# A change to a kernel

A Trainium2 kernel in Tile. Each change is traced through the code before it is run; then its result is given, and at the end why.

## The inputs

From the reference program:

~~~python
D_MODEL = 1024
BATCH = 1
SEQ = 512
DEPTH = 2
N_MIXERS = 2
EPS = 1e-6
LRU_WIDTH = 1280
LRU_BLOCKS = 10
LRU_BLOCK_W = LRU_WIDTH // LRU_BLOCKS
LRU_CONV = 4
LRU_C = 8.0
N_HEADS = 16
HEAD_DIM = 64
N_KV = 4
GROUP = N_HEADS // N_KV
N_BRANCH = 3
CMP_BLOCK = 32
CMP_STRIDE = 16
CMP_HIDDEN = 256
SEL_BLOCK = 64
N_SELECT = 8
WINDOW = 512
Q_BLOCK = 64
FORCED_BONUS = 1e4
NEG = -1e30
Q_COLS = N_HEADS * HEAD_DIM
KV_COLS = 2 * N_KV * HEAD_DIM
NSA_IN = Q_COLS + N_BRANCH * KV_COLS + N_BRANCH * N_HEADS
D_FF = 3072
FFN_CONV = 3
kernel_name = "hybrid_rglru_nsa_convffn"
_drawn_inputs = setup_inputs
def setup_inputs(seed: int = 0) -> dict:
    key = jax.random.key(seed)
    ks = iter(jax.random.split(key, 32))
    n_a = len(range(0, DEPTH, N_MIXERS))
    n_b = len(range(1, DEPTH, N_MIXERS))
    def nrm(shape, scale):
        return jax.random.normal(next(ks), shape, jnp.float32) * scale
    def gain(shape):
        return 1.0 + nrm(shape, 0.05)
    x = nrm((BATCH, SEQ, D_MODEL), 1.0)
    lru_norm_g = gain((n_a, D_MODEL))
    lru_w_in = nrm((n_a, D_MODEL, 2 * LRU_WIDTH), D_MODEL ** -0.5)
    lru_conv_w = nrm((n_a, LRU_CONV, LRU_WIDTH), LRU_CONV ** -0.5)
    lru_conv_b = nrm((n_a, LRU_WIDTH), 0.02)
    lru_gate_w = nrm((n_a, 2, LRU_BLOCKS, LRU_BLOCK_W, LRU_BLOCK_W), LRU_BLOCK_W ** -0.5)
    lru_gate_b = nrm((n_a, 2, LRU_WIDTH), 0.1)
    a_c = jax.random.uniform(next(ks), (n_a, LRU_WIDTH), jnp.float32, 0.9, 0.999)
    s = a_c ** (1.0 / LRU_C)
    lru_a_param = jnp.log(s) - jnp.log1p(-s)
    lru_w_out = nrm((n_a, LRU_WIDTH, D_MODEL), LRU_WIDTH ** -0.5)
    nsa_norm_g = gain((n_b, D_MODEL))
    nsa_w_in = nrm((n_b, D_MODEL, NSA_IN), D_MODEL ** -0.5)
    nsa_cmp_pos = nrm((n_b, 2, CMP_BLOCK, HEAD_DIM), 0.1)
    nsa_cmp_w1 = nrm((n_b, 2, CMP_BLOCK * HEAD_DIM, CMP_HIDDEN), (CMP_BLOCK * HEAD_DIM) ** -0.5)
    nsa_cmp_b1 = nrm((n_b, 2, CMP_HIDDEN), 0.02)
    nsa_cmp_w2 = nrm((n_b, 2, CMP_HIDDEN, HEAD_DIM), CMP_HIDDEN ** -0.5)
    nsa_w_out = nrm((n_b, Q_COLS, D_MODEL), Q_COLS ** -0.5)
    ffn_norm_g = gain((DEPTH, D_MODEL))
    ffn_w_in = nrm((DEPTH, D_MODEL, 2 * D_FF), D_MODEL ** -0.5)
    ffn_conv_w = nrm((DEPTH, FFN_CONV, D_FF), FFN_CONV ** -0.5)
    ffn_conv_b = nrm((DEPTH, D_FF), 0.02)
    ffn_w_out = nrm((DEPTH, D_FF, D_MODEL), D_FF ** -0.5)
    final_norm_g = gain((D_MODEL,))
    return {"x": x, "lru_norm_g": lru_norm_g, "lru_w_in": lru_w_in, "lru_conv_w": lru_conv_w,
            "lru_conv_b": lru_conv_b, "lru_gate_w": lru_gate_w, "lru_gate_b": lru_gate_b,
            "lru_a_param": lru_a_param, "lru_w_out": lru_w_out, "nsa_norm_g": nsa_norm_g,
            "nsa_w_in": nsa_w_in, "nsa_cmp_pos": nsa_cmp_pos, "nsa_cmp_w1": nsa_cmp_w1,
            "nsa_cmp_b1": nsa_cmp_b1, "nsa_cmp_w2": nsa_cmp_w2, "nsa_w_out": nsa_w_out,
            "ffn_norm_g": ffn_norm_g, "ffn_w_in": ffn_w_in, "ffn_conv_w": ffn_conv_w,
            "ffn_conv_b": ffn_conv_b, "ffn_w_out": ffn_w_out, "final_norm_g": final_norm_g}
def setup_inputs(seed=0):
    import zlib
    import numpy as np
    out = dict(_drawn_inputs(seed))
    spreads = {}
    factors = {'lru_gate_b': 3.014, 'nsa_norm_g': 2.73, 'nsa_cmp_b1': 8.0, 'ffn_conv_b': 3.863}
    for name, (base, spread) in spreads.items():
        noise = np.random.default_rng([zlib.crc32(name.encode()), seed]).standard_normal(out[name].shape)
        drawn = base * np.exp(spread * noise) if base else spread * noise
        out[name] = __import__('jax').numpy.asarray(drawn.astype(out[name].dtype))
    for name, factor in factors.items():
        out[name] = (out[name] * factor).astype(out[name].dtype)
    return out
~~~

## The kernel

This version passes the check below. Parts that the changes do not touch are left out, as marked.

~~~python
from contextlib import ExitStack
import numpy as np
import concourse.bass as bass
import concourse.bacc as bacc
import concourse.tile as tile
from concourse import mybir
from concourse.bass_utils import run_bass_kernel_spmd
F32 = mybir.dt.float32
F32R = mybir.dt.float32r
AF = mybir.ActivationFunctionType
ALU = mybir.AluOpType
AX = mybir.AxisListType
NEG = -1e30
NT = 512
KD = 8
NB = 10
NF = 24
DMA = 3
NP = 10
ORD = (3, 0, 2, 1)
BASE = 10
HP = 100
KA, DEF = 8, 5
FILL = ((-.1, .2), (.2, .5), (.66, .8), (.8, 1.), (1., 1.18), (1.18, 1.36), (1.36, 1.54), (1.68, 1.8),
        (1.8, 2.), (2., 2.25), (2.66, 2.8)) + ((2.3, 2.45), (2.45, 2.6)) + tuple(
            (2.8 + .19 * m, 2.99 + .19 * m) for m in range(6))
SLOPE = [2.0 ** (-0.5 * (h + 1)) for h in range(16)]
P_LRUG, P_NSAG, P_FFNG, P_FING = 0, 8, 16, 32
P_CW, P_CB, P_GB, P_AP = 40, 80, 90, 110
P_FW, P_FB = 120, 264
P_B1, P_POS = 312, 316
P_END = 380
C_ID, C_D, C_DC, C_SC, C_ROW, C_ONE, C_SL = 0, 128, 640, 768, 776, 777, 778
C_END = 794
def constants():
    c = np.zeros((128, C_END), np.float32)
    p = np.arange(128)[:, None]
    c[:, C_ID:C_ID + 128] = np.eye(128)
    d = np.arange(512)[None] - 384 - p
    c[:, C_D:C_D + 512] = np.where(d <= 0, d, NEG)
    for i in range(4):
        t = 128 * i + p
        j = np.arange(32)[None]
        dd = np.where((16 * j + 31 <= t) & (j < 31), 16 * j + 15.5 - t, NEG)
        c[:, C_DC + 32 * i:C_DC + 32 * i + 32] = dd
# ... lines 46 to 48 left out
    c[:, C_ROW] = np.arange(128) >= 31
    c[:, C_ONE] = 1.0
    c[:, C_SL:C_SL + 16] = SLOPE
    return c
class Trunk:
    def __init__(self, ctx, tc, a, stages):
        self.ctx, self.tc, self.a, self.stages = ctx, tc, a, stages
        self.nc = tc.nc
        nc = self.nc
        self.T, self.V, self.S, self.G = nc.tensor, nc.vector, nc.scalar, nc.gpsimd
        ep = lambda **k: ctx.enter_context(tc.tile_pool(**k))
        self.cp = ep(name="cp", bufs=1)
        self.wp = ep(name="wp", bufs=2)
        self.np_ = ep(name="np", bufs=2)
    def plan(self):
        a, w = self.a, []
        nsa = (0, 0)
        if "lru" in self.stages:
            gw = lambda n: (a["lru_gate"][n], 256, True)
            for n in range(NB):
                w.append((a["lru_in"][n], 1024, True))
                w.append((a["lru_in"][NB + n], 1024, True))
                if n > 0:
                    w.append(gw(n - 1))
            oa = [(a["lru_oa"][m], 128 * KA, True) for m in range(KD)]
            ob = [(a["lru_ob"][m], 128 * (NB - KA), True) for m in range(KD)]
            w += [gw(NB - 1)] + oa[:DEF] + ob[:DEF]
            for m in range(DEF, KD):
                w += [oa[m], ob[m]]
        for l in range(2):
            if l == 1 and "nsa" in self.stages:
                n0 = len(w)
                w += self.nsa_plan()
                nsa = (n0, len(w) + DMA)
            if f"ffn{l}" in self.stages:
                for f in range(NF):
                    w.append((a["ffn_in"][l, f], 1024, True))
                    w.append((a["ffn_in"][l, NF + f], 1024, True))
                for m in range(KD):
                    for c in range(3):
                        w.append((a["ffn_out"][l, m, c], 1024, True))
        self.ws, self.wi, self.wd, self.wsp = w, 0, 0, 0
        self.wraw, self.wt = {}, {}
        self.wx_in = lambda i: not nsa[0] <= i < nsa[1]
        self.spl = 2
    def wtile(self, i, dt, name):
        if i % 3 == 2 and self.wx_in(i):
            return self.wx.tile([128, 1024], dt, name=name + "x")
        return self.wp.tile([128, 1024], dt, name=name)
    def _dma(self, i):
        src, n, sp = self.ws[i]
        raw = self.wtile(i, F32, "wraw")
        self.nc.sync.dma_start(raw[:, :n], src)
        self.wraw[i] = raw
    def _split(self, i):
        src, n, sp = self.ws[i]
        raw = self.wraw.pop(i)
        hi = self.wtile(i, F32R, "whi")
        lo = self.wtile(i, F32R, "wlo")
        self.S.activation(hi[:, :n], raw[:, :n], AF.Copy)
        self.V.tensor_sub(lo[:, :n], raw[:, :n], hi[:, :n].bitcast(F32))
        self.wt[i] = (hi, lo)
    def w(self):
        i = self.wi
        self.wi += 1
        while self.wd < min(i + DMA, len(self.ws)):
            self._dma(self.wd)
            self.wd += 1
        while self.wsp < min(i + 1 + self.spl, len(self.ws)):
            with self.tc.high_priority(offset=HP):
                self._split(self.wsp)
            self.wsp += 1
        return self.wt.pop(i)
    def mm3(self, ps, wh, wl, xh, xl, first, last):
        mm = self.T.matmul
        mm(ps, wh, xh, start=first, stop=False)
        mm(ps, wh, xl, start=False, stop=False)
        mm(ps, wl, xh, start=False, stop=last)
    def proj(self, ps, w, xs, ks, nk=KD, M=128, off=0):
        hi, lo = w
        for j, k in enumerate(ks):
            xh, xl = xs[k]
            sl = slice(j * M, (j + 1) * M)
            self.mm3(ps, hi[:, sl], lo[:, sl], xh, xl, k == 0, k == nk - 1)
    def tact(self, out, in_, func, **k):
        ins = self.S.activation(out, in_, func, **k)
        ins = getattr(ins, "ins", ins)
        grp = {AF.Tanh: AF.Sigmoid}.get(func, func)
        if grp == self.tgrp:
            deps = [] if self.manual else self.tins[:1]
        else:
            deps, self.tins, self.tgrp = self.tins, [], grp
        for d in deps:
            self.tc.add_manual_dep(ins, d, mybir.DependencyInfo(
                mybir.DependencyClass.NoSync, mybir.DependencyReason.DATA), reason="table order")
        self.tins.append(ins.name)
    def norm_begin(self, gcol):
        self.gcol = gcol
        self.ssum = self.np_.tile([128, NT], F32, name="ssum", bufs=1)
        self.xs = [None] * KD
    def norm_add(self, k, split=True):
        if split:
            self.norm_split(k)
        self.norm_sq(k)
    def norm_split(self, k):
        x = self.x[k]
        g = self.prm[:, self.gcol + k:self.gcol + k + 1]
        xh = self.cp.tile([128, NT], F32R, name=f"xh{k}")
        xl = self.cp.tile([128, NT], F32R, name=f"xl{k}")
        self.S.activation(xh, x, AF.Copy, scale=g)
        self.V.scalar_tensor_tensor(xl, x, g, xh.bitcast(F32), op0=ALU.mult, op1=ALU.subtract)
        self.xs[k] = (xh, xl)
    def norm_sq(self, k):
        x = self.x[k]
        if k == 0:
            self.S.activation(self.ssum, x, AF.Square)
        else:
            sq = self.np_.tile([128, NT], F32, name="sq")
            self.S.activation(sq, x, AF.Square)
            self.V.tensor_add(self.ssum, self.ssum, sq)
    def norm_finish(self, newps):
        T, V = self.T, self.V
        for k in self.sqpend:
            self.norm_sq(k)
        self.sqpend = []
        ps = newps()
        for t in range(4):
            T.matmul(ps[:, t:t + 1], self.ssum[:, 128 * t:128 * t + 128],
                     self.cst[:, C_ONE:C_ONE + 1], start=True, stop=True)
        v = self.np_.tile([128, 4], F32, name="nv", bufs=1)
        V.tensor_scalar(v, ps[:, :4], 1.0 / 1024.0, 1e-6, op0=ALU.mult, op1=ALU.add)
        self.rtok = self.np_.tile([128, 4], F32, name="rtok", bufs=1)
        self.G.tensor_tensor(self.rtok, v, self.mhalf, op=ALU.pow)
    def norm_spread(self, newps):
        T = self.T
        ps = newps()
        for t in range(4):
            T.matmul(ps[:, 128 * t:128 * t + 128], self.rtok[:, t:t + 1].to_broadcast([128, 128]),
                     self.ident, start=True, stop=True)
        self.rbc = self.np_.tile([128, NT], F32, name="rbc", bufs=1)
        self.S.activation(self.rbc, ps, AF.Copy)
    def start(self):
        nc, a = self.nc, self.a
        self.prm = self.cp.tile([128, P_END], F32, name="prm")
        self.cst = self.cp.tile([128, C_END], F32, name="cst")
        self.x = [self.cp.tile([128, NT], F32, name=f"x{k}") for k in range(KD)]
        self.plan()
        self.tins, self.tgrp, self.manual = [], None, False
        self.mhalf = self.cp.tile([128, 4], F32, name="mhalf")
        self.V.memset(self.mhalf, -0.5)
        warm = self.cp.tile([128, 4], F32, name="warm")
        self.S.activation(warm, self.mhalf, AF.Copy)
        nc.scalar.dma_start(self.prm, a["prm"])
        for k in range(KD):
            nc.sync.dma_start(self.x[k], a["x"][k])
            if k in (0, 3):
                self._dma(self.wd)
                self.wd += 1
        nc.scalar.dma_start(self.cst, a["cst"])
        self.ident = self.cst[:, C_ID:C_ID + 128]
    def run(self):
        wx = ExitStack()
        extra = lambda: wx.enter_context(self.tc.tile_pool(name="wx", bufs=1))
        self.wx = extra()
        self.start()
        st = self.stages
        g0 = {"lru": P_LRUG, "ffn0": P_FFNG, "nsa": P_NSAG, "ffn1": P_FFNG + 8}
        seq = [s for s in ("lru", "ffn0", "nsa", "ffn1") if s in st]
        self.norm_begin(g0[seq[0]])
        self.sqpend = list(range(KD))
        for k in range(KD):
            self.norm_split(k)
            if k in (0, 4):
                self._split(self.wsp)
                self.wsp += 1
        for s, nx in zip(seq, seq[1:] + [None]):
            self.next_g = g0[nx] if nx else P_FING
            self.next_split = nx is not None
            if s == "lru":
                self.lru()
            elif s == "nsa":
                wx.close()
                self.spl = 1
                self.nsa()
                self.wx = extra()
                self.spl = 2
            else:
                self.ffn(int(s[-1]))
        if self.next_split or seq[-1][:3] != "ffn":
            with self.tc.tile_pool(name="fin_ps", bufs=2, space=bass.MemoryType.PSUM) as fp:
                for _ in self.final(slice(0, NT), lambda: fp.tile([128, NT], F32, name="acc")):
                    pass
        wx.close()
    def resid(self, m, ps, last=True):
        self.V.tensor_add(self.x[m], ps, self.x[m])
        if last:
            if m == 0:
                self.norm_begin(self.next_g)
            self.norm_add(m, self.next_split)
    def final(self, ts, newps, sq=None):
        T, V, prm = self.T, self.V, self.prm
        n = (ts.stop - ts.start) // 128
        parts = [self.ssum[:, ts]] + ([sq] if sq is not None else [])
        ps = newps()
        for t in range(n):
            for j, p in enumerate(parts):
                T.matmul(ps[:, t:t + 1], p[:, 128 * t:128 * t + 128], self.cst[:, C_ONE:C_ONE + 1],
                         start=(j == 0), stop=(j == len(parts) - 1))
        v = self.np_.tile([128, 4], F32, name="fv")
        V.tensor_scalar(v[:, :n], ps[:, :n], 1.0 / 1024.0, 1e-6, op0=ALU.mult, op1=ALU.add)
        rt = self.np_.tile([128, 4], F32, name="frt")
        self.G.tensor_tensor(rt[:, :n], v[:, :n], self.mhalf[:, :n], op=ALU.pow)
        yield
        ps = newps()
        for t in range(n):
            T.matmul(ps[:, 128 * t:128 * t + 128], rt[:, t:t + 1].to_broadcast([128, 128]),
                     self.ident, start=True, stop=True)
        for k in range(KD):
            x = self.x[k][:, ts]
            if "raw" not in self.stages:
                V.scalar_tensor_tensor(x, x, prm[:, P_FING + k:P_FING + k + 1], ps[:, :128 * n],
                                       op0=ALU.mult, op1=ALU.mult)
            (self.nc.scalar if k % 2 else self.nc.sync).dma_start(self.a["out"][k][:, ts], x)
    def lru(self):
        S, V, G, T, prm = self.S, self.V, self.G, self.T, self.prm
        with ExitStack() as s:
            hp = s.enter_context(self.tc.tile_pool(name="lru_h", bufs=1))
            p = s.enter_context(self.tc.tile_pool(name="lru_t", bufs=2))
            acc = s.enter_context(self.tc.tile_pool(name="lru_ps", bufs=6, space=bass.MemoryType.PSUM))
            col = lambda c: prm[:, c:c + 1]
            newacc = lambda: acc.tile([128, NT], F32, name="acc")
            py, px, pg = {}, {}, {}
            y, xc, xcs, r, ig, u, sq = {}, {}, {}, {}, {}, {}, {}
            hy = {}
            def project(d, n):
                d[n] = acc.tile([128, NT], F32, name="acc")
                self.proj(d[n], self.w(), self.xs, range(KD))
            def yev(n):
                y[n] = hp.tile([128, NT], F32R, name=f"hh{n}").bitcast(F32)
                V.tensor_mul(y[n], py[n], self.rbc)
            def conv(n):
                xr = p.tile([128, NT], F32, name="xr")
                V.tensor_mul(xr, px[n], self.rbc)
                xc[n] = p.tile([128, NT], F32, name="xc", bufs=3)
                S.activation(xc[n], xr, AF.Identity, scale=col(P_CW + 30 + n), bias=col(P_CB + n))
                for k in (2, 1, 0):
                    d = 3 - k
                    V.scalar_tensor_tensor(xc[n][:, d:], xr[:, :NT - d], col(P_CW + 10 * k + n),
                                           xc[n][:, d:], op0=ALU.mult, op1=ALU.add)
                ch = p.tile([128, NT], F32R, name="ch")
                cl = p.tile([128, NT], F32R, name="cl")
                S.activation(ch, xc[n], AF.Copy)
                V.tensor_sub(cl, xc[n], ch.bitcast(F32))
                xcs[n] = (ch, cl)
            def gate_mm(n):
                hi, lo = self.w()
                pg[n] = []
                for j in range(2):
                    ps = acc.tile([128, NT], F32, name="pg", bufs=2)
                    sl = slice(128 * j, 128 * j + 128)
                    self.mm3(ps, hi[:, sl], lo[:, sl], *xcs[n], True, True)
                    pg[n].append(ps)
            def gate_act(n):
                r[n] = hp.tile([128, NT], F32R, name=f"hl{n}").bitcast(F32)
                ig[n] = p.tile([128, NT], F32, name="ig", bufs=6)
                self.tact(r[n], pg[n][0], AF.Sigmoid, bias=col(P_GB + n))
                self.tact(ig[n], pg[n][1], AF.Sigmoid, bias=col(P_GB + 10 + n))
                u[n] = p.tile([128, NT], F32, name="u", bufs=6)
                self.tact(u[n], r[n], AF.Tanh, scale=self.sp[:, 0, n:n + 1])
                G.tensor_mul(ig[n], ig[n], xc[n])
            def exps(ns):
                for n in ns:
                    self.tact(r[n], r[n], AF.Exp, scale=self.sp[:, 1, n:n + 1])
            def sqrts(ns):
                for n in ns:
                    sq[n] = p.tile([128, NT], F32, name="sqr", bufs=5)
                    self.tact(sq[n], u[n], AF.Sqrt)
            def gelus(ns):
                for n in ns:
                    self.tact(y[n], y[n], AF.Gelu_apprx_tanh)
            def back1(n):
                V.scalar_tensor_tensor(u[n], r[n], 1.0, u[n], op0=ALU.add, op1=ALU.mult)
                S.activation(r[n], u[n], AF.Copy, scale=-1.0, bias=1.0)
                V.tensor_mul(ig[n], ig[n], sq[n])
            def back2(n):
                V.scalar_tensor_tensor(ig[n], r[n], 1.0, ig[n], op0=ALU.add, op1=ALU.mult)
                V.tensor_tensor_scan(u[n], r[n], ig[n], 0.0, op0=ALU.mult, op1=ALU.add)
                G.tensor_mul(u[n], u[n], y[n])
            def back3(n):
                hh = hp.tile([128, NT], F32R, name=f"hh{n}")
                hl = hp.tile([128, NT], F32R, name=f"hl{n}")
                S.activation(hh, u[n], AF.Copy)
                V.tensor_sub(hl, u[n], hh.bitcast(F32))
                hy[n] = (hh, hl)
            groups = [[n, n + 1] for n in range(0, NB, 2)]
            late = []
            def at(d, *fs):
                while len(late) <= d:
                    late.append([])
                late[d] += fs
            def tick():
                if late:
                    for f in late.pop(0):
                        f()
            def burst(ns):
                at(0, lambda: exps(ns))
                at(1, lambda: sqrts(ns))
                at(2, lambda: gelus(ns))
                for j, n in enumerate(ns):
                    at(2 + j, lambda n=n: back1(n))
                    at(3 + j, lambda n=n: back2(n))
                    at(4 + j, lambda n=n: back3(n))
            last = {g[-1]: g for g in groups}
            for n in range(NB):
                project(py, n)
                if n > 0:
                    conv(n - 1)
                if n > 1:
                    gate_act(n - 2)
                    if n - 2 in last:
                        burst(last[n - 2])
                tick()
                project(px, n)
                if n > 0:
                    gate_mm(n - 1)
                if n == 0:
                    self.norm_finish(newacc)
                    self.norm_spread(newacc)
                    self.sp = self.softplus(hp)
                yev(n)
                tick()
            def outp(ps, ks):
                hi, lo = self.w()
                for j, k in enumerate(ks):
                    sl = slice(j * 128, j * 128 + 128)
                    self.mm3(ps, hi[:, sl], lo[:, sl], *hy[k], k == 0, k == NB - 1)
            conv(NB - 1)
            gate_act(NB - 2)
            if NB - 2 in last:
                burst(last[NB - 2])
# ... lines 389 to 396 left out
            for m in range(DEF):
                po[m] = acc.tile([128, NT], F32, name="acc")
# ... lines 399 to 402 left out
            for m in range(DEF, KD):
                po[m] = acc.tile([128, NT], F32, name="acc")
# ... lines 405 to 407 left out
    def softplus(self, hp):
        V, S = self.V, self.S
        t = lambda nm: hp.tile([128, NB], F32, name="sp_" + nm)
        z, nz, mx, ab, ex = t("z"), t("nz"), t("mx"), t("ab"), t("ex")
        V.tensor_scalar(z, self.prm[:, P_AP:P_AP + NB], -1.0, None, op0=ALU.mult)
        V.tensor_scalar(mx, z, 0.0, None, op0=ALU.max)
        V.scalar_tensor_tensor(ab, z, -1.0, z, op0=ALU.mult, op1=ALU.max)
        self.tact(ex, ab, AF.Exp, scale=-1.0)
        d, q, q2, po = t("d"), t("q"), t("q2"), t("po")
        V.tensor_scalar(d, ex, 2.0, None, op0=ALU.add)
        V.reciprocal(d, d)
        V.tensor_mul(q, ex, d)
        V.tensor_mul(q2, q, q)
        V.tensor_scalar(po, q2, 2.0 / 17.0, 2.0 / 15.0, op0=ALU.mult, op1=ALU.add)
        for k in (13, 11, 9, 7, 5, 3, 1):
            V.tensor_mul(po, po, q2)
            V.tensor_scalar(po, po, 2.0 / k, None, op0=ALU.add)
        V.tensor_mul(po, po, q)
        V.tensor_add(po, po, mx)
        sp = hp.tile([128, 2, NB], F32, name="sp")
        V.tensor_scalar(sp[:, 0], po, 4.0, None, op0=ALU.mult)
        V.tensor_scalar(sp[:, 1], po, -8.0, None, op0=ALU.mult)
        return sp
    def ffn(self, l):
        S, V, prm = self.S, self.V, self.prm
        col = lambda c: prm[:, c:c + 1]
        with ExitStack() as s:
            hp = s.enter_context(self.tc.tile_pool(name=f"ffn_h{l}", bufs=1))
            p = s.enter_context(self.tc.tile_pool(name=f"ffn_t{l}", bufs=2))
            acc = s.enter_context(self.tc.tile_pool(name=f"ffn_ps{l}", bufs=8, space=bass.MemoryType.PSUM))
            h = []
            for f in range(NF):
                pa = acc.tile([128, NT], F32, name="acc")
                self.proj(pa, self.w(), self.xs, range(KD))
                newacc = lambda: acc.tile([128, NT], F32, name="acc")
                if f == 0:
                    self.norm_finish(newacc)
                pb = acc.tile([128, NT], F32, name="acc")
                self.proj(pb, self.w(), self.xs, range(KD))
                if f == 0:
                    self.norm_spread(newacc)
                ar = p.tile([128, NT], F32, name="ar")
                V.tensor_mul(ar, pa, self.rbc)
                t = p.tile([128, NT], F32, name="t")
                c = P_FW + 72 * l + f
# ... lines 453 to 458 left out
                b = p.tile([128, NT], F32, name="b")
                V.tensor_mul(b, pb, self.rbc)
                V.tensor_mul(b, b, t)
                hh = hp.tile([128, NT], F32R, name=f"fh{f}")
                hl = hp.tile([128, NT], F32R, name=f"fl{f}")
                S.activation(hh, b, AF.Copy)
                V.tensor_sub(hl, b, hh.bitcast(F32))
                h.append((hh, hl))
            for m in range(KD if self.next_split else KD - 1):
                ps = newacc()
                for c in range(3):
                    self.proj(ps, self.w(), h, range(8 * c, 8 * c + 8), nk=NF)
                self.resid(m, ps)
            if not self.next_split:
                m = KD - 1
                ws = [self.w() for c in range(3)]
                fin = iter(())
                for hf in range(2):
                    ts = slice(256 * hf, 256 * hf + 256)
                    hs = [(a[:, ts], b[:, ts]) for a, b in h]
                    ps = newacc()
                    for c in range(3):
                        self.proj(ps[:, :256], ws[c], hs, range(8 * c, 8 * c + 8), nk=NF)
                        next(fin, None)
                    V.tensor_add(self.x[m][:, ts], ps[:, :256], self.x[m][:, ts])
                    sq = self.np_.tile([128, NT], F32, name="sq")
                    S.activation(sq[:, :256], self.x[m][:, ts], AF.Square)
                    fin = self.final(ts, newacc, sq[:, :256])
                for _ in fin:
                    pass
    def nsa_plan(self):
        a = self.a
        i = lambda m: (a["nsa_in"][m], 1024, True)
        w = [i(m) for m in (8, 9, 10, 11)]
        w += [(a["nsa_v"][c], 1024, True) for c in range(4)]
        w += [(a["nsa_g"], 384, True)]
        w += [i(m) for m in (12, 14, 0, 1)]
        w += [i(m) for m in (2, 3, 13, 15, 4, 5, 6, 7)]
        w += [(a["nsa_out"][h, m], 512, True) for h in range(2) for m in range(KD)]
        return w
    def nsa(self):
        S, V, G, T, prm, cst = self.S, self.V, self.G, self.T, self.prm, self.cst
        tc, a = self.tc, self.a
        with ExitStack() as s:
            kp = s.enter_context(tc.tile_pool(name="nsa_k", bufs=1))
            qp = s.enter_context(tc.tile_pool(name="nsa_q", bufs=4))
            K2h = [kp.tile([128, 2, NT], F32R, name=f"K2h{g}") for g in range(4)]
            K2l = [kp.tile([128, 2, NT], F32R, name=f"K2l{g}") for g in range(4)]
            V2 = kp.tile([128, 4, 2, 4, 128], F32R, name="V2")
            Kch = kp.tile([128, 4, 32], F32R, name="Kch")
            Kcl = kp.tile([128, 4, 32], F32R, name="Kcl")
            Vc = kp.tile([128, 4, 128], F32R, name="Vc")
            gtok = kp.tile([128, 4, 48], F32, name="gtok")
            Q = {}
            def project():
                ps = newacc()
                self.proj(ps, self.w(), self.xs, range(KD))
                return ps
            def q_parts(m, ps):
                st = {}
                def qn():
                    st["qn"] = qp.tile([128, NT], F32, name="qn", bufs=1)
                    V.scalar_tensor_tensor(st["qn"], ps(), cst[:, C_SC + m:C_SC + m + 1], self.rbc,
                                           op0=ALU.mult, op1=ALU.mult)
                def ahi():
                    qa = Q[2 * m] = qp.tile([128, NT], F32R, name="qa")
                    S.activation(qa[:64], st["qn"][:64], AF.Copy)
                def bhi():
                    qb = Q[2 * m + 1] = qp.tile([128, NT], F32R, name="qb")
                    S.activation(qb[64:], st["qn"][64:], AF.Copy)
                def alo():
                    qa = Q[2 * m]
                    V.tensor_sub(qa[64:], st["qn"][:64], qa[:64].bitcast(F32))
                def blo():
                    qb = Q[2 * m + 1]
                    V.tensor_sub(qb[:64], st["qn"][64:], qb[64:].bitcast(F32))
                return [(0, "V", qn), (1, "S", ahi), (2, "S", bhi), (2, "V", alo), (3, "V", blo)]
            def k_parts(br, j, ps):
                st = {}
                def kn():
                    st["kn"] = qp.tile([128, NT], F32, name="qn", bufs=1)
                    V.tensor_mul(st["kn"], ps(), self.rbc)
                def hi(gg, o):
                    S.activation(K2h[2 * j + gg][64 * o:64 * o + 64, br], st["kn"][64 * gg:64 * gg + 64], AF.Copy)
                def lo(gg, o):
                    g = 2 * j + gg
                    V.tensor_sub(K2l[g][64 * o:64 * o + 64, br], st["kn"][64 * gg:64 * gg + 64],
                                 K2h[g][64 * gg:64 * gg + 64, br].bitcast(F32))
                r = [(0, "V", kn)]
                for n, (gg, o) in enumerate(((0, 0), (1, 1), (0, 1), (1, 0))):
                    r.append((1 + n, "S", lambda gg=gg, o=o: hi(gg, o)))
                    r.append((2 + n, "V", lambda gg=gg, o=o: lo(gg, o)))
                return r
            def q_tile(m):
                ps = project()
                for d, e, f in q_parts(m, lambda: ps):
                    f()
            def k_tile(br, j):
                ps = project()
                for d, e, f in k_parts(br, j, lambda: ps):
                    f()
            cs = s.enter_context(ExitStack())
            cp = cs.enter_context(tc.tile_pool(name="nsa_c", bufs=1))
            accp = cs.enter_context(tc.tile_pool(name="nsa_acc", bufs=4, space=bass.MemoryType.PSUM))
            newacc = lambda: accp.tile([128, NT], F32, name="acc")
            vps = cs.enter_context(tc.tile_pool(name="nsa_vps", bufs=1, space=bass.MemoryType.PSUM))
            Gt = [cp.tile([128, 16, 4, 31], F32, name=f"G{kv}") for kv in range(2)]
            for kv in range(2):
                for j in range(2):
                    ps = project()
                    if kv == 0 and j == 0:
                        self.norm_finish(newacc)
                        self.norm_spread(newacc)
                    t0 = cp.tile([128, NT], F32, name="t0", bufs=2)
                    V.tensor_mul(t0, ps, self.rbc)
                    tv = t0.rearrange("p (c l) -> p l c", l=16)
                    for gg in range(2):
                        b = 64 * gg
                        for par in range(2):
                            ob = 64 * par
                            for hf in range(2):
                                src = tv[b:b + 64, par::2, hf:hf + 31]
                                pc = P_POS + 32 * kv + 16 * par + 8 * hf
                                pos = prm[b:b + 64, pc:pc + 8].unsqueeze(2).to_broadcast([64, 8, 31])
                                eng = V if hf == 0 else G
                                eng.tensor_add(Gt[kv][ob:ob + 64, 8 * hf:8 * hf + 8, 2 * j + gg, :],
                                               src, pos)
            pv = [vps.tile([128, NT], F32, name=f"v{t}") for t in range(4)]
            for c in range(4):
                hi, lo = self.w()
                for kk in range(2):
                    k = 2 * c + kk
                    xh, xl = self.xs[k]
                    sl = slice(512 * kk, 512 * kk + 512)
                    for t in range(4):
                        ts = slice(128 * t, 128 * t + 128)
                        T.matmul(pv[t], xh[:, ts], hi[:, sl], start=(k == 0), stop=False)
                        T.matmul(pv[t], xh[:, ts], lo[:, sl], start=False, stop=False)
                        T.matmul(pv[t], xl[:, ts], hi[:, sl], start=False, stop=(k == 7))
            for t in range(4):
                rt = self.rtok[:, t:t + 1]
                pvv = pv[t].rearrange("p (b g d) -> p b g d", b=2, g=4)
                hi = V2[:, t, :, :, 0:64]
                S.activation(hi, pvv, AF.Copy, scale=rt)
                V.scalar_tensor_tensor(V2[:, t, :, :, 64:128], pvv, rt, hi.bitcast(F32),
                                       op0=ALU.mult, op1=ALU.subtract)
            hi, lo = self.w()
            pg = newacc()
            for k in range(KD):
                xh, xl = self.xs[k]
                sl = slice(48 * k, 48 * k + 48)
                self.mm3(pg[:48], hi[:, sl], lo[:, sl], xh, xl, k == 0, k == 7)
            gT = qp.tile([128, NT], F32, name="qn", bufs=1)
            V.tensor_mul(gT[:48], pg[:48], self.rbc[:48])
            self.tact(gT[:48], gT[:48], AF.Sigmoid)
            pt = newacc()
            for t in range(4):
                T.transpose(pt[:, 48 * t:48 * t + 48], gT[:48, 128 * t:128 * t + 128], self.ident[:48, :48])
            V.tensor_copy(gtok, pt[:, :192].rearrange("p (t c) -> p t c", t=4))
            V.tensor_scalar(gtok[:, 0, 0:16], gtok[:, 0, 0:16], cst[:, C_ROW:C_ROW + 1], None, op0=ALU.mult)
            for br in range(2):
                k_tile(br, 0)
            hid = []
            w1 = []
            for kv in range(2):
                pm = [newacc() for _ in range(2)]
                for c in range(4):
                    raw = cp.tile([128, 1024], F32, name="w1", bufs=3)
                    self.nc.sync.dma_start(raw, a["cmp_w1"][kv, c])
                    for jj in range(4):
                        j = 4 * c + jj
                        for m in range(2):
                            T.matmul(pm[m][:, :124], raw[:, 256 * jj + 128 * m:256 * jj + 128 * m + 128],
                                     Gt[kv][:, j].rearrange("p g c -> p (g c)"),
                                     start=(j == 0), stop=(j == 15))
                hd = cp.tile([128, 2, 4, 32], F32, name=f"hid{kv}")
                V.memset(hd[:, :, :, 31:32], 0.0)
                for m in range(2):
                    self.tact(hd[:, m, :, :31], pm[m][:, :124].rearrange("p (g c) -> p g c", g=4),
                              AF.Gelu_apprx_tanh, bias=prm[:, P_B1 + 2 * kv + m:P_B1 + 2 * kv + m + 1])
                hid.append(hd)
            w2 = cp.tile([128, 512], F32, name="w2")
            self.nc.sync.dma_start(w2, a["cmp_w2"])
            pk = newacc()
            for m in range(2):
                T.matmul(pk[:, :128], w2[:, 128 * m:128 * m + 128],
                         hid[0][:, m].rearrange("p g c -> p (g c)"), start=(m == 0), stop=(m == 1))
            Kcf = Kch.rearrange("p g c -> p (g c)")
            S.activation(Kcf, pk[:, :128], AF.Copy)
            V.tensor_sub(Kcl.rearrange("p g c -> p (g c)"), pk[:, :128], Kcf.bitcast(F32))
            hv4 = cp.tile([128, 2, 4, 4, 32], F32, name="hv4")
            for m in range(2):
                V.tensor_copy(hv4[:, m], hid[1][:, m].unsqueeze(2).to_broadcast([128, 4, 4, 32]))
            pk = newacc()
            for g in range(4):
                for m in range(2):
                    T.matmul(pk[:, 64 * g:64 * g + 64], hv4[:, m, g].rearrange("p r c -> p (r c)"),
                             w2[:, 256 + 128 * m:256 + 128 * m + 64], start=(m == 0), stop=(m == 1))
            pkv = pk[:, :256].rearrange("p (g d) -> p g d", g=4)
            S.activation(Vc[:, :, :64], pkv, AF.Copy)
            V.tensor_sub(Vc[:, :, 64:], pkv, Vc[:, :, :64].bitcast(F32))
            q_tile(0)
            q_tile(1)
            cs.close()
            ap_ = s.enter_context(tc.tile_pool(name="nsa_a", bufs=2))
            ps_ = s.enter_context(tc.tile_pool(name="nsa_ps", bufs=1, space=bass.MemoryType.PSUM))
            newT = lambda: ps_.tile([128, NT], F32, name="pT", bufs=3)
            newS = lambda: ps_.tile([128, NT], F32, name="pS", bufs=2)
            newP = lambda dt: ap_.tile([128, NT], dt, name="P", bufs=NP)
            oT = {}
            Vz = ap_.tile([128, 4, 128], F32R, name="Vz", bufs=1)
            G.memset(Vz.bitcast(F32), 0.0)
            todo = {}
            def at(step, eng, f):
                todo.setdefault(step, {}).setdefault(eng, []).append(f)
            Pc, Ps, Po = {}, {}, {}
            afill = lambda: ps_.tile([128, NT], F32, name="fill", bufs=1)
            def compressed(g, s0, d):
# ... lines 677 to 679 left out
                def qk(i):
                    if i == 0:
                        st["pc"] = afill()
                    for r in range(4):
                        lq = Q[4 * g + r][:, 128 * i:128 * i + 128]
                        co = st["pc"][:, 128 * i + 32 * r:128 * i + 32 * r + 32]
                        T.matmul(co, lq, Kch[:, g], start=True, stop=False)
                        T.matmul(co, lq, Kcl[:, g], start=False, stop=True)
                def add():
                    st["X"] = ap_.tile([128, NT], F32, name="X", bufs=1)
                    dt = cst[:, C_DC:C_DC + 128].rearrange("p (i c) -> p i c", c=32)
                    V.tensor_add(v4(st["X"]), v4(st["pc"]), dt.unsqueeze(2).to_broadcast([128, 4, 4, 32]))
                def mx():
                    st["mx"] = ap_.tile([128, 16], F32, name="mx", bufs=1)
                    V.reduce_max(st["mx"], v3(st["X"]), axis=AX.X)
                def sub():
                    V.tensor_sub(v3(st["X"]), v3(st["X"]), st["mx"].unsqueeze(2).to_broadcast([128, 16, 32]))
                def slope():
                    sl = cst[:, C_SL + 4 * g:C_SL + 4 * g + 4].unsqueeze(2).to_broadcast([128, 4, 32])
                    for i in range(4):
                        G.tensor_mul(v4(st["X"])[:, i], v4(st["X"])[:, i], sl)
                def norm():
                    sm = st["sm"] = ap_.tile([128, 4, 4], F32, name="smc", bufs=1)
                    V.reduce_sum(sm.rearrange("p i r -> p (i r)"), v3(st["X"]), axis=AX.X)
                    V.reciprocal(sm, sm)
                    V.tensor_mul(sm, sm, gtok[:, :, 4 * g:4 * g + 4])
                def scale():
                    sm = st["sm"].rearrange("p i r -> p (i r)").unsqueeze(2)
                    G.tensor_mul(v3(st["X"]), v3(st["X"]), sm.to_broadcast([128, 16, 32]))
                def tr():
                    st["pt"] = newT()
                    for i in range(4):
                        ts = slice(128 * i, 128 * i + 128)
                        T.transpose(st["pt"][:, ts], st["X"][:, ts], self.ident)
                def hi():
                    ph = ap_.tile([128, NT], F32R, name="ch", bufs=1)
                    S.activation(ph, st["pt"], AF.Copy)
                    Pc[g] = [ph]
                def lo():
                    pl = ap_.tile([128, NT], F32R, name="cl", bufs=1)
                    V.tensor_sub(pl, st["pt"], Pc[g][0].bitcast(F32))
                    Pc[g].append(pl)
                    for r in range(4):
                        q = slice(32 * r, 32 * r + 32)
                        V.tensor_copy(Vz[q, r], Vc[q, g].bitcast(F32))
# ... lines 725 to 737 left out
            def scores(u, steps):
# ... lines 739 to 744 left out
                def qk(b):
                    st["sp", b] = newS()
                    for r in range(b * per, b * per + per):
                        lq = Q[4 * g + r][:, qs]
                        so = st["sp", b][:, n * (r % per):n * (r % per) + n]
                        T.matmul(so, lq, K2h[g][:, br, :n], start=True, stop=False)
                        T.matmul(so, lq, K2l[g][:, br, :n], start=False, stop=True)
                def red(b):
                    if b == 0:
                        st["sm"] = ap_.tile([128, 4], F32, name="sm", bufs=3)
                        st["nm"] = ap_.tile([128, 4], F32, name="nm")
                        st["c"] = ap_.tile([128, 4], F32, name="c", bufs=3)
                    pt = newP(F32)
                    for r in range(b * per, b * per + per):
                        o = n * (r % per)
                        Ps[u].append(pt[:, o:o + n])
                        V.tensor_tensor_reduce(pt[:, o:o + n], st["sp", b][:, o:o + n],
                                               cst[:, C_D + 384 - 128 * i:C_D + 512], -SLOPE[4 * g + r],
                                               3e38, ALU.add, ALU.min, accum_out=st["nm"][:, r:r + 1])
                def ex(b):
                    for r in range(b * per, b * per + per):
                        pp = Ps[u][r]
                        self.tact(pp, pp, AF.Exp, scale=-1.0, bias=st["nm"][:, r:r + 1],
                                  accum_out=st["sm"][:, r:r + 1])
                def cc(r0, r1):
                    c = st["c"][:, r0:r1]
                    gc = 16 * (br + 1) + 4 * g
                    V.reciprocal(c, st["sm"][:, r0:r1])
                    V.tensor_mul(c, c, gtok[:, i, gc + r0:gc + r1])
                def sc(r):
                    G.tensor_scalar(Ps[u][r], Ps[u][r], st["c"][:, r:r + 1], 1.0, op0=ALU.mult, op1=ALU.mult)
# ... lines 776 to 789 left out
            def values(u, steps):
# ... lines 791 to 793 left out
                def tr(kt):
                    st["t", kt] = newT()
                    for r in range(4):
                        T.transpose(st["t", kt][:, 128 * r:128 * r + 128],
                                    Ps[u][r][:, 128 * kt:128 * kt + 128], self.ident)
                def hi(kt):
                    st["h", kt] = ap_.tile([128, NT], F32R, name="ph", bufs=3)
                    S.activation(st["h", kt], st["t", kt], AF.Copy)
                def lo(kt):
                    st["l", kt] = self.np_.tile([128, NT], F32R, name="sq")
                    V.tensor_sub(st["l", kt], st["t", kt], st["h", kt].bitcast(F32))
                def pv(kt):
                    if br == 0 and kt == 0:
                        Po[g, i] = ps_.tile([128, NT], F32, name="pO", bufs=2)
                    po = Po[g, i]
                    last = br == 1 and kt == i
                    T.matmul(po, V2[:, kt, br, g], st["h", kt], start=(br == 0 and kt == 0), stop=False)
                    if last:
                        for r in range(4):
                            for pc in Pc[g]:
                                T.matmul(po[:, 128 * r:128 * r + 128], Vz[:, r], pc[:, qs],
                                         start=False, stop=False)
                    T.matmul(po, V2[:, kt, br, g], st["l", kt], start=False, stop=last)
# ... lines 817 to 825 left out
                def tmp():
                    st["tmp"] = self.np_.tile([128, 4, 128], F32, name="ssum", bufs=1)
                    S.activation(st["tmp"][:64], pov()[64:], AF.Copy)
                def add():
                    st["o"] = ap_.tile([128, 2, 128], F32, name="Ou", bufs=1)
                    for e in range(2):
                        V.tensor_add(st["o"][64 * e:64 * e + 64], pov()[:64, e::2], st["tmp"][:64, e::2])
                def ohi():
                    if g not in oT:
                        pl_, hn, ln = (ap_, f"oh{g}", f"ol{g}") if g < 2 else (kp, f"K2h{g - 2}", f"K2l{g - 2}")
                        oT[g] = (pl_.tile([128, 2, NT], F32R, name=hn, bufs=1),
                                 pl_.tile([128, 2, NT], F32R, name=ln, bufs=1))
                    S.activation(oT[g][0][:, :, qs], st["o"], AF.Copy)
                def olo():
                    oh, ol = oT[g]
                    V.tensor_sub(ol[:, :, qs], st["o"], oh[:, :, qs].bitcast(F32))
# ... lines 842 to 845 left out
            def proj_in(kind, x):
                def run(steps):
                    st = {}
                    def ch(k):
                        if k == 0:
                            st["ps"], st["w"] = afill(), self.w()
                        hi, lo = st["w"]
                        sl = slice(128 * k, 128 * k + 128)
                        self.mm3(st["ps"], hi[:, sl], lo[:, sl], *self.xs[k], k == 0, k == KD - 1)
                    for k in range(KD):
                        at(steps[k], "T", lambda k=k: ch(k))
                    s1 = steps[-1] + 1
                    if kind == "q":
                        parts = q_parts(x, lambda: st["ps"])
                    else:
                        parts = k_parts(*x, lambda: st["ps"])
                    for d, e, f in parts:
                        at(s1 + d, e, f)
                return KD, run
            def proj_out(hf, m, newps):
                def run(steps):
                    st = {}
                    def ch(j):
                        if j == 0:
                            st["ps"], st["w"] = newps(), self.w()
                        hi, lo = st["w"]
                        sl = slice(128 * j, 128 * j + 128)
                        oh, ol = oT[2 * hf + j // 2]
                        self.mm3(st["ps"], hi[:, sl], lo[:, sl], oh[:, j % 2], ol[:, j % 2], j == 0, j == 3)
                    for j in range(4):
                        at(steps[j], "T", lambda j=j: ch(j))
                    at(steps[-1] + 1, "V", lambda: self.resid(m, st["ps"], last=(hf == 1)))
# ... lines 878 to 938 left out
def body(tc, a, stages=("lru", "ffn0", "nsa", "ffn1")):
    with ExitStack() as ctx:
        Trunk(ctx, tc, a, stages).run()
# ... lines 942 to 948 left out
    prm = [col(f["lru_norm_g"][0]), col(f["nsa_norm_g"][0]), col(f["ffn_norm_g"][0]),
           col(f["ffn_norm_g"][1]), col(f["final_norm_g"])]
# ... lines 951 to 985 left out
def kernel(**inputs):
    nc = bacc.Bacc("TRN2", target_bir_lowering=False, num_devices=1)
    arrays, a = {}, {}
    for name, v in pack(inputs).items():
        arrays[f"in_{name}_dram"] = v
        a[name] = nc.dram_tensor(f"in_{name}_dram", v.shape, mybir.dt.from_np(v.dtype),
                                 kind="ExternalInput").ap()
    a["out"] = nc.dram_tensor("out_0_dram", (8, 128, 512), F32, kind="ExternalOutput").ap()
# ... lines 994 to 999 left out
~~~

## The check

Each version is built for the chip and then run in the instruction-level simulator with its race detector on. The run must end, and the outputs must be finite and agree with the reference within bounds. A version can fail by a data race, a semaphore race, a deadlock, NaN or inf, wrong values, a read of memory that it has not written, or a refusal by the build. The simulator fills memory that was never written with NaN and refuses most reads of bytes that still belong to an earlier tile. Tile gives a tile its slot at its first write; tiles of one tag take their slots in the order in which the code first writes them, while other ready work may be reordered; a deadlock over slots is found when the kernel is built.

## Change 1, to the kernel above

~~~diff
--- before.py
+++ after.py
@@ -16,6 +16,8 @@
 NB = 10
 NF = 24
 DMA = 3
+WARM = 10
+KG = 3
 NP = 10
 ORD = (3, 0, 2, 1)
 BASE = 10
@@ -68,8 +70,10 @@
             for n in range(NB):
                 w.append((a["lru_in"][n], 1024, True))
                 w.append((a["lru_in"][NB + n], 1024, True))
-                if n > 0:
+                if n > 1:
                     w.append(gw(n - 1))
+                if n == 1:
+                    w.append(gw(0))
             oa = [(a["lru_oa"][m], 128 * KA, True) for m in range(KD)]
             ob = [(a["lru_ob"][m], 128 * (NB - KA), True) for m in range(KD)]
             w += [gw(NB - 1)] + oa[:DEF] + ob[:DEF]
@@ -98,15 +102,17 @@
     def _dma(self, i):
         src, n, sp = self.ws[i]
         raw = self.wtile(i, F32, "wraw")
-        self.nc.sync.dma_start(raw[:, :n], src)
         self.wraw[i] = raw
+        if i > 0:
+            self.nc.sync.dma_start(raw[:, :n], src)
     def _split(self, i):
         src, n, sp = self.ws[i]
         raw = self.wraw.pop(i)
         hi = self.wtile(i, F32R, "whi")
         lo = self.wtile(i, F32R, "wlo")
-        self.S.activation(hi[:, :n], raw[:, :n], AF.Copy)
-        self.V.tensor_sub(lo[:, :n], raw[:, :n], hi[:, :n].bitcast(F32))
+        for c in ([slice(0, n // 2), slice(n // 2, n)] if i == 0 else [slice(0, n)]):
+            self.S.activation(hi[:, c], raw[:, c], AF.Copy)
+            self.V.tensor_sub(lo[:, c], raw[:, c], hi[:, c].bitcast(F32))
         self.wt[i] = (hi, lo)
     def w(self):
         i = self.wi
@@ -149,7 +155,7 @@
     def norm_add(self, k, split=True):
         if split:
             self.norm_split(k)
-        self.norm_sq(k)
+        self.norm_sq(k, k == 0)
     def norm_split(self, k):
         x = self.x[k]
         g = self.prm[:, self.gcol + k:self.gcol + k + 1]
@@ -158,9 +164,9 @@
         self.S.activation(xh, x, AF.Copy, scale=g)
         self.V.scalar_tensor_tensor(xl, x, g, xh.bitcast(F32), op0=ALU.mult, op1=ALU.subtract)
         self.xs[k] = (xh, xl)
-    def norm_sq(self, k):
+    def norm_sq(self, k, first):
         x = self.x[k]
-        if k == 0:
+        if first:
             self.S.activation(self.ssum, x, AF.Square)
         else:
             sq = self.np_.tile([128, NT], F32, name="sq")
@@ -168,13 +174,13 @@
             self.V.tensor_add(self.ssum, self.ssum, sq)
     def norm_finish(self, newps):
         T, V = self.T, self.V
-        for k in self.sqpend:
-            self.norm_sq(k)
-        self.sqpend = []
         ps = newps()
+        parts = [self.ssum] + ([self.ssum2] if self.ssum2 is not None else [])
+        self.ssum2 = None
         for t in range(4):
-            T.matmul(ps[:, t:t + 1], self.ssum[:, 128 * t:128 * t + 128],
-                     self.cst[:, C_ONE:C_ONE + 1], start=True, stop=True)
+            for j, s in enumerate(parts):
+                T.matmul(ps[:, t:t + 1], s[:, 128 * t:128 * t + 128], self.cst[:, C_ONE:C_ONE + 1],
+                         start=(j == 0), stop=(j == len(parts) - 1))
         v = self.np_.tile([128, 4], F32, name="nv", bufs=1)
         V.tensor_scalar(v, ps[:, :4], 1.0 / 1024.0, 1e-6, op0=ALU.mult, op1=ALU.add)
         self.rtok = self.np_.tile([128, 4], F32, name="rtok", bufs=1)
@@ -198,14 +204,27 @@
         self.V.memset(self.mhalf, -0.5)
         warm = self.cp.tile([128, 4], F32, name="warm")
         self.S.activation(warm, self.mhalf, AF.Copy)
-        nc.scalar.dma_start(self.prm, a["prm"])
+        self._dma(0)
+        src, n, _ = self.ws[0]
+        h0, h1 = slice(0, n // 2), slice(n // 2, n)
+        nc.scalar.dma_start(self.prm[:, :P_CW], a["prm"][:, :P_CW])
+        nc.sync.dma_start(self.wraw[0][:, h0], src[:, h0])
         for k in range(KD):
             nc.sync.dma_start(self.x[k], a["x"][k])
-            if k in (0, 3):
-                self._dma(self.wd)
-                self.wd += 1
+            if k == 1:
+                nc.sync.dma_start(self.wraw[0][:, h1], src[:, h1])
+            if k == 4:
+                self._dma(1)
+                self.wd = 2
         nc.scalar.dma_start(self.cst, a["cst"])
+        nc.scalar.dma_start(self.prm[:, P_CW:], a["prm"][:, P_CW:])
         self.ident = self.cst[:, C_ID:C_ID + 128]
+    def warm_up(self, newps, n):
+        z = self.np_.tile([128, NT], F32R, name="ssum", bufs=1)
+        self.V.memset(z.bitcast(F32), 0.0)
+        ps = newps()
+        for _ in range(n):
+            self.T.matmul(ps, z[:, :128], z, start=True, stop=True)
     def run(self):
         wx = ExitStack()
         extra = lambda: wx.enter_context(self.tc.tile_pool(name="wx", bufs=1))
@@ -215,9 +234,16 @@
         g0 = {"lru": P_LRUG, "ffn0": P_FFNG, "nsa": P_NSAG, "ffn1": P_FFNG + 8}
         seq = [s for s in ("lru", "ffn0", "nsa", "ffn1") if s in st]
         self.norm_begin(g0[seq[0]])
-        self.sqpend = list(range(KD))
+        self.ssum2 = self.np_.tile([128, NT], F32, name="rbc", bufs=1)
         for k in range(KD):
             self.norm_split(k)
+            if k < KG:
+                sq = self.ssum2 if k == 0 else self.np_.tile([128, NT], F32, name="sq")
+                self.G.tensor_mul(sq, self.x[k], self.x[k])
+                if k > 0:
+                    self.G.tensor_add(self.ssum2, self.ssum2, sq)
+            else:
+                self.norm_sq(k, k == KG)
             if k in (0, 4):
                 self._split(self.wsp)
                 self.wsp += 1
@@ -277,6 +303,7 @@
             acc = s.enter_context(self.tc.tile_pool(name="lru_ps", bufs=6, space=bass.MemoryType.PSUM))
             col = lambda c: prm[:, c:c + 1]
             newacc = lambda: acc.tile([128, NT], F32, name="acc")
+            self.warm_up(newacc, WARM)
             py, px, pg = {}, {}, {}
             y, xc, xcs, r, ig, u, sq = {}, {}, {}, {}, {}, {}, {}
             hy = {}
@@ -360,7 +387,8 @@
                     at(4 + j, lambda n=n: back3(n))
             last = {g[-1]: g for g in groups}
             for n in range(NB):
-                project(py, n)
+                if n != 1:
+                    project(py, n)
                 if n > 0:
                     conv(n - 1)
                 if n > 1:
@@ -373,6 +401,7 @@
                     gate_mm(n - 1)
                 if n == 0:
                     self.norm_finish(newacc)
+                    project(py, 1)
                     self.norm_spread(newacc)
                     self.sp = self.softplus(hp)
                 yev(n)
~~~

### Trace

1. The hunks, in order.
- Constants `WARM = 10` and `KG = 3` are added.
- `plan`: the `gw(0)` entry comes from `if n == 1`, and `gw(n - 1)` only from `n > 1`.
- `_dma`: for `i == 0` only the dictionary entry is made and no DMA is issued. `_split(0)` works in two halves of 512 columns.
- `norm_sq` takes a `first` flag, and `norm_add` passes `k == 0`. `norm_finish` drops the `sqpend` loop and sums `ssum` and `ssum2` in PSUM columns 0..3 of one "acc" bank.
- `start`: `prm` is loaded as columns 0..39 and 40..379. Weight 0 is loaded in two halves, and weight 1 after `x[4]`.
- `warm_up`: `z` of tag "ssum" in pool `np`, bufs 1, F32R [128,512]. It also takes one "acc" PSUM tile and runs ten matmuls.
- `run`: `ssum2` takes tag "rbc" in pool `np`, bufs 1. GpSimd squares k = 0..2, and ScalarE with VectorE sum k = 3..7.
- `lru`: `self.warm_up(newacc, WARM)` runs first, and `project(py, 1)` moves between `norm_finish` and `norm_spread`.

2. Weight order. The list begins in[0], in[10], in[1], in[11], gw(0), in[2], in[12], gw(1). Consumption is py0 = 0, px0 = 1, py1 = 2 (moved), px1 = 3, gate_mm(0) = 4, py2 = 5. In a middle trip, n = 5, the list gives in[5], in[15], gw(4), and the code calls py5, px5, gate_mm(4). The last trip ends on gate_mm(8), and `gw(NB - 1)` follows in the list. Indices agree throughout.

3. Weight prefetch. `start` runs `_dma(0)`, the two half loads and `_dma(1)`, then `self.wd = 2`. In `run`, k = 0 splits weight 0 and k = 4 splits weight 1, so `wsp` is 2. The first `w()` has i = 0: it loads weight 2 and splits it from pool `wx`, because 2 % 3 is 2. Does every column of `wraw[0]` get bytes before `_split(0)`? `h0` covers 0..511 and `h1` covers 512..1023, both issued in `start`. The split slices have the same bounds, so each half has its producer.

4. `prm` halves. The first load covers columns 0..39, which holds the gains `P_LRUG` 0 to `P_FING` + 7 = 39. The second covers 40..379, with conv, gate and softplus parameters, first read in `lru` after `start` has issued it. Every column is written, and Tile orders the reads on the tile's writes.

5. Sum of squares. k = 0 writes `ssum2` directly, and k = 1 and 2 go through "sq" and `G.tensor_add`. k = 3 is `norm_sq(3, True)`, the first write of `ssum`, and k = 4..7 add to it. All eight blocks are covered once. The GpSimd operands are all in SBUF, so its lack of a PSUM port is no matter. The later `norm_add` passes `k == 0`, and `self.ssum2 = None` is set after first use, so the `ffn` and `nsa` norms use `ssum` alone.

6. Accumulation flags in `norm_finish`. For each t, `start` is set at j = 0 and `stop` at j = 1. Column t finishes its pair before column t + 1 clears the bank's bits. The Trainium skill's PSUM page says `first_mm` clears bits and not data, so finished columns keep their values.

7. Tag "rbc". `ssum2` is first written in `run`; its last readers are the `norm_finish` matmuls. The next tile of the tag is `self.rbc`, first written by `self.S.activation(self.rbc, ps, AF.Copy)` in `norm_spread`, which needs `rtok`, which needs those same matmuls. The old tile's last read lies upstream of the new tile's first write, so this handover can proceed.

8. Tag "ssum", bufs 1. Which tiles take it, and in what order? `norm_begin` names `self.ssum`, whose first write is `norm_sq(3, True)` inside `run`'s loop. That loop ends before `self.lru()` is called. Then `z = self.np_.tile([128, NT], F32R, name="ssum", bufs=1)` is first written by `self.V.memset(z.bitcast(F32), 0.0)`. So `self.ssum` holds the only slot, and `z` must wait for its release. A release depends on all accessors of the tile. The last accessors of `self.ssum` are the `norm_finish` matmuls with `s[:, 128 * t:128 * t + 128]` as stationary operand, which the code reaches only at n = 0, after `project(px, 0)`.

9. Can those matmuls run ahead of the warm-up? Other ready work may be reordered, so being later in the code is not by itself a block. Their output is `ps = newps()`, an "acc" tile of `lru_ps`. Tiles of that tag are first written in this code order: warm-up `ps` (1), `py[0]` (2), `px[0]` (3), `norm_finish`'s `ps` (4), `py[1]` (5), `norm_spread`'s `ps` (6). Six slots hold all six, so space is not short. Yet tile 4 may not have its first write before tile 1 has had its own. Tile 1's first write is `self.T.matmul(ps, z[:, :128], z, start=True, stop=True)`, which reads `z`.

10. The chain closes into a ring:
- the memset of `z` waits for the "ssum" slot;
- the slot waits for the `norm_finish` reads of `self.ssum`;
- those matmuls wait for their turn in tag "acc" behind the warm-up tile;
- the warm-up matmul waits for the memset of `z`.
Could `py[0]` get through and relieve it? It is also behind the warm-up tile in tag "acc", and it releases nothing of "ssum". Does any earlier point free `self.ssum`? The old `sqpend` calls are gone, and the only readers before its next naming are in `norm_finish`. The ring holds on every schedule.

11. Remaining places. Without the ring, `z` would be legal: the memset is written through an F32 view, and [128,128] by [128,512] fills exactly one 2 KiB bank. The warm-up PSUM tile is never read, which leaves no stale value anywhere. For n = 1 the `if n != 1` guard skips a second `project(py, 1)`, and `yev(1)` finds `py[1]` present. For the seventh "acc" tile, `px[1]`, the rotation returns to the warm-up's slot, which has no readers. None of these adds a fault.

12. Weighing. The index, coverage and flag checks in steps 2 to 7 close. The one fault is the slot cycle of steps 8 to 10, between "ssum" with one buffer and the first-write order of "acc". It depends on no timing and is met while slots are assigned, before any value is computed. The forecast is a deadlock reported when the kernel is built.

Verdict before the run: it deadlocks (chance of passing: 4 in 100).

### Result

The version deadlocked.

~~~text
DeadlockException: Deadlock detected!
Tile ssum_170 (needed by I-171, InstMemset from kernel.py::224) is waiting for a slot of tag 'ssum' (without tag= or offset=, a tile's tag is its name) of pool 'np' (bufs=1); all of that tag's slots are held by ssum_97.
Tile wraw_377 (needed by I-378, InstDMACopy from kernel.py::107) is waiting for a slot of tag 'wraw' (without tag= or offset=, a tile's tag is its name) of pool 'wp' (bufs=2); all of that tag's slots are held by wraw_215, wraw_259.
Tile whi_217 (needed by I-219, InstActivation from kernel.py::114) is waiting for a slot of tag 'whi' (without tag= or offset=, a tile's tag is its name) of pool 'wp' (bufs=2); all of that tag's slots are held by whi_104, whi_136.
Tile wrawx_443 (needed by I-444, InstDMACopy from kernel.py::107) is waiting for a slot of tag 'wrawx' (without tag= or offset=, a tile's tag is its name) of pool 'wx' (bufs=1); all of that tag's slots are held by wrawx_347.
Tile whix_349 (needed by I-351, InstActivation from kernel.py::114) is waiting for a slot of tag 'whix' (without tag= or offset=, a tile's tag is its name) of pool 'wx' (bufs=1); all of that tag's slots are held by whix_186.
If the tiles on a line above must be live at the same time, raise bufs= for their tag or give some of them another tag.
  line 1023, in kernel: with tile.TileContext(nc) as tc:
~~~

## Trying a fix

Steps 8 to 10 found this fault: `ssum_170`, for the memset I-171, is `z`, and `ssum_97` is `self.ssum` in the one slot of `np`. The waits on `wp` and `wx` weights follow. The repair needs a slot that is free before `norm_finish`; tag "ch" of `lru_t` supplies one.

~~~diff
--- before.py
+++ after.py
@@ -220,6 +220,6 @@
         nc.scalar.dma_start(self.prm[:, P_CW:], a["prm"][:, P_CW:])
         self.ident = self.cst[:, C_ID:C_ID + 128]
-    def warm_up(self, newps, n):
-        z = self.np_.tile([128, NT], F32R, name="ssum", bufs=1)
+    def warm_up(self, pool, newps, n):
+        z = pool.tile([128, NT], F32R, name="ch")
         self.V.memset(z.bitcast(F32), 0.0)
         ps = newps()
@@ -304,5 +304,5 @@
             col = lambda c: prm[:, c:c + 1]
             newacc = lambda: acc.tile([128, NT], F32, name="acc")
-            self.warm_up(newacc, WARM)
+            self.warm_up(p, newacc, WARM)
             py, px, pg = {}, {}, {}
             y, xc, xcs, r, ig, u, sq = {}, {}, {}, {}, {}, {}, {}
~~~

`z` has the shape and dtype of the "ch" tiles, so no space is added, and it is the first tile of that tag. Its memset waits for nothing, the ten matmuls free it, and `conv(1)` can then reuse its slot. `self.ssum` keeps its own slot until `norm_finish`. The moved `project(py, 1)` uses weight 2 from `wx`, in list order. What remains is a fault that the deadlock hid, such as one in the new norm sums or split loads. Chance of passing: 90 in 100.

The patched version passed the check.

The pass confirms that `z` in "ch" ends the wait and that nothing behind it breaks the check; the patched version was not run on a chip. The patch cures the fault and keeps every part of the change. `conv(1)` can take the slot of `z` once the warm-up matmuls are done, and the code issues those before the matmuls of its own input. The norm sums and split loads passed together; no run tested one of them alone.

## Why change 1 failed

The rule comes from the slot statement under "The check": a tile gets its slot at its first write, and tiles of one tag are first written in code order. A tag whose slots are all held, here its only one, therefore cannot serve a new tile when that tile's consumer makes the first write of a tile that stands, in another tag's order, ahead of the tile first written by each holder's last reader. Before the change no second "ssum" tile was named between the writes of `self.ssum` and `norm_finish`, and "acc" began with `py[0]`.

On a chip. The build stops while the instructions are being ordered, so no program exists and nothing reaches a chip.

The trace in hindsight. Steps 8 to 10 decided it: one "ssum" slot, the later `z`, and the "acc" first-write order from the warm-up tile to `norm_finish`. One sentence of step 10 is too strong: `norm_finish` does not hold the only readers of `self.ssum`, since `self.V.tensor_add(self.ssum, self.ssum, sq)` also reads it for k = 4 to 7. Those adds do not need the warm-up, so the ring is unchanged. The "acc" link in step 9 is inferred, since the message names no PSUM tile. The patched version supports it: it leaves the "acc" order as it was, takes `z` out of "ssum", and passes. It also keeps the split `prm` load, `ssum2`, the half-split of weight 0 and the moved `project(py, 1)`, which supports steps 2 to 7.

To carry over. When added code borrows a tag, find the live tiles that already hold its slots and trace their last readers. If no slot is free, check whether those readers wait, through data or through the first-write order of another tag, for the borrower's own consumer.
